# A change to a kernel

A Trainium2 kernel in raw Bass. Each change is traced through the code before it is run; then its result is given, and at the end why.

## The inputs

From the reference program:

~~~python
D_MODEL = 1024
BATCH = 1
SEQ = 512
DEPTH = 2
DEC_BATCH = 8
DEC_SEQ = 4
PAST_LEN = 256
PAGE_SIZE = 128
N_EVEN = (DEPTH + 1) // 2
N_ODD = DEPTH // 2
RET_HEADS = 4
RET_DK = 128
RET_DV = 128
RET_CHUNK = 128
RET_THETA = 10000.0
SG_GROUPS = 4
SG_CH = 128
SG_CHUNK = 128
RET_W = RET_HEADS * RET_DK
SG_W = SG_GROUPS * SG_CH
EVEN_IN = 4 * RET_W + 2 * SG_W
EVEN_OUT = RET_HEADS * RET_DV + SG_W
NSA_HEADS = 16
NSA_KV = 4
HEAD_DIM = D_MODEL // NSA_HEADS
NSA_REP = NSA_HEADS // NSA_KV
NSA_Q_W = NSA_HEADS * HEAD_DIM
NSA_KV_W = 6 * NSA_KV * HEAD_DIM
ODD_IN = NSA_Q_W + NSA_KV_W + 3 * NSA_HEADS
CMP_LEN = 32
CMP_STRIDE = 16
SEL_BLK = 64
SEL_TOPK = 16
SEL_QBLK = 64
WINDOW = 512
WIN_BLK = 128
ROPE_DIM = HEAD_DIM // 4
ROPE_THETA = 500000.0
ATTN_SCALE = HEAD_DIM ** -0.5
D_FF = ((8 * D_MODEL // 3 + 127) // 128) * 128
CONV_W = 3
EPS = 1e-6
NEG = -1e30
FORCE = 1e9
kernel_name = 'retnet_gmlp_nsa_convffn_hybrid_step'
~~~

The reference program's inputs, by name, type and shape:

~~~text
x_prompt: float32 [1, 512, 1024]
x_sample: float32 [8, 4, 1024]
state_ret: float32 [1, 8, 4, 128, 128]
cache_cmp: float32 [1, 20, 128, 2, 4, 64]
cache_sel: float32 [1, 20, 128, 2, 4, 64]
state_win: float32 [1, 8, 256, 2, 4, 64]
state_ffn: float32 [2, 8, 2, 5632]
page_table: int32 [8, 2]
norm_mix_pre: float32 [2, 1024]
norm_mix_post: float32 [2, 1024]
norm_ffn_pre: float32 [2, 1024]
norm_ffn_post: float32 [2, 1024]
e_w_in: float32 [1, 1024, 3072]
e_w_out: float32 [1, 1024, 1024]
e_sg_ln_g: float32 [1, 512]
e_sg_ln_b: float32 [1, 512]
e_sg_w: float32 [1, 4, 128, 128]
e_sg_b: float32 [1, 4, 128]
o_w_in: float32 [1, 1024, 2608]
o_w_out: float32 [1, 1024, 1024]
o_pe_k: float32 [1, 32, 64]
o_pe_v: float32 [1, 32, 64]
o_phi_k: float32 [1, 32, 64, 64]
o_phi_v: float32 [1, 32, 64, 64]
f_w_in: float32 [2, 1024, 5632]
f_conv_w: float32 [2, 3, 5632]
f_conv_b: float32 [2, 5632]
f_w_out: float32 [2, 2816, 1024]
~~~

## The kernel

This version passes the check below. Parts that the changes do not touch are left out, as marked.

~~~python
from contextlib import ExitStack
import numpy as np
import concourse.bass as bass
from concourse import mybir
F32 = mybir.dt.float32
F32R = mybir.dt.float32r
ALU = mybir.AluOpType
ACT = mybir.ActivationFunctionType
AX_X = mybir.AxisListType.X
P = 128
D = 1024
DC = D // P
SEQ, DB, DS = 512, 8, 4
NS = DB * DS
T = NS + SEQ
TH = T // 2
TQ = T // 4
NT = 1 + SEQ // P
RH, DK = 4, 128
FF = 2816
FH = FF // P // 2
G, R, HD = 4, 4, 64
# ... lines 23 to 28 stand in the diff
NBLK = (2 * DB + 1) * NCS
EPS = 1e-6
SCALE = HD ** -0.5
NEG = -1e30
BIG = 3e38
UNIT = 2048
THETA_E = 1.0 / (10000.0 ** np.linspace(0.0, 1.0, DK // 2))
THETA_O = 1.0 / (500000.0 ** (np.arange(0, 16, 2) / 16.0))
GAMMA = 1.0 - 2.0 ** (-5.0 - np.arange(RH))
def tile_start(t):
    return 0 if t == 0 else NS + P * (t - 1)
def shape_constants():
    pos = np.concatenate([np.tile(PAST + np.arange(DS), DB), np.arange(SEQ)]).astype(np.float64)
# ... lines 42 to 68 left out
    c["same_s"] = same.astype(np.float64)
    c["row_of_s"] = (np.arange(DS)[:, None] == (s % DS)[None, :]).astype(np.float64)
    c["batch_of"] = (s[:, None] // DS == np.arange(DB)[None, :]).astype(np.float64)
    c["ident"] = np.eye(P)
    sel = np.zeros((P, 4, P))
    for q in range(4):
        sel[32 * q, q] = 1
    c["spread"] = sel.reshape(P, -1)
    x = np.arange(SEQ)
    c["causal"] = np.where(x[None, :] - (SEQ - P) <= i[:, None], 0, NEG)
    cm, cv = np.zeros((P, 4, NCP)), np.zeros((P, 4, NCP))
    for t in range(4):
        ok = (np.arange(NCP) * 16 + 31)[None, :] <= (P * t + i)[:, None]
# ... lines 82 to 88 stand in the diff
    c["pair_of"] = pj.reshape(P, -1)
    return {k: np.ascontiguousarray(v, dtype=np.float32) for k, v in c.items()}
CONSTANTS = shape_constants()
# ... lines 92 to 97 left out
        for half in range(2):
# ... lines 99 to 114 left out
class Order:
    def __init__(self, eng, chain):
        self.eng, self.chain, self.count, self.last = eng, chain, {}, None
    def __call__(self, ins, sem=None):
        sem = self.chain if sem is None else sem
# ... lines 120 to 122 left out
    def wait(self):
        self.eng.wait_ge(*self.last)
def build_program(nc, a, o):
    with ExitStack() as ctx:
        sems = {}
        def sem(name):
            if name not in sems:
                sems[name] = ctx.enter_context(nc.semaphore(name))
            return sems[name]
        place = {"at": 16512}
        def sb(name, shape, dt=F32, at=None):
            size = int(np.prod(shape[1:])) * 4
            size = (size + 31) // 32 * 32
            off = place["at"] if at is None else at
            assert off + size <= nc.sbuf_usable_end, (name, off, size)
            t = nc.alloc_sbuf_tensor_at(name, shape, dt, offset=off)
            if at is None:
                place["at"] = off + size
            return t
        xT = sb("xT", [P, DC, T])
        hH, hL = sb("hH", [P, DC, T], F32R), sb("hL", [P, DC, T], F32R)
# ... lines 144 to 150 left out
        kcs = sb("kcs", [P, DB, 2, NCS])
        vcs = sb("vcs", [2 * NCS, DB, P])
        pe_bias = sb("pe_bias", [P, 2])
        rq, rr = sb("rq", [P, TQ]), sb("rr", [P, TQ])
        R0 = place["at"]
# ... lines 156 to 193 left out
        place["at"] = sin_at
        qds, inner_s = sb("qds", [P, RH, NS]), sb("inner_s", [NS, RH, NS])
        hsqs = [swp, cosE]
        place["at"] = R0
        xin = sb("xin", [P, NT, D])
        gin = sb("gin", [8, D])
        phiK, phiV = sb("phiK", [P, CL, P]), sb("phiV", [P, CL, P])
        cT = sb("cT", [P, 2, 2 * DB + 1, PAST])
        pages = sb("pages", [P, 4, 512])
        pe_in = sb("pe_in", [CL, 2, P])
        vct = sb("vct", [P, DB, 2, NCS], at=R0 + (DC + 2) * T * 4)
        place["at"] = R0
# ... lines 206 to 212 stand in the diff
        place["at"] = O1
        qTj, ksT, kwT = sb("qTj", [P, R, SEQ]), sb("ksT", [P, 2, SEQ]), sb("kwT", [P, 2, SEQ])
        sm, pr, pT = sb("sm", [P, 2, SEQ]), sb("pr", [P, 2, SEQ]), sb("pT", [P, 2, SEQ])
        causal = sb("causal_sb", [P, SEQ])
        cmask, cvalid = sb("cmask", [P, 4, NCP]), sb("cvalid", [P, 4, NCP])
# ... lines 218 to 236 stand in the diff
        b4, b5, b6, b7 = (misc[:, n, :] for n in range(4))
        scratch = nc.dram_tensor("gate_scratch", (NS, 16, 3), F32).ap()
        def halves(ap):
# ... lines 240 to 246 left out
        phase = sem("phase")
# ... lines 248 to 271 left out
        ret_ready, mixed, mix_ready = sem("ret_ready"), sem("mixed"), sem("mix_ready")
        rows_land, rows_turned, rows_ev = sem("rows_land"), sem("rows_turned"), sem("rows_ev")
        prev_set, tap0, conv_done, gelu_done = sem("prev_set"), sem("tap0"), sem("conv_done"), sem("gelu_done")
# ... lines 275 to 283 stand in the diff
        c_scored, c_sub, c_exped, c_ready, c_turned, c_ev = (sem("c_scored"), sem("c_sub"), sem("c_exped"), sem("c_ready"),
# ... lines 285 to 309 stand in the diff
        def unit_source(u):
            kind, layer, n, _ = UNITS[u]
            s = u % 2
# ... lines 313 to 341 left out
        def _(sp):
            for u in range(LAST_UNIT):
# ... lines 344 to 351 left out
                for dst, src in unit_source(u):
                    sp.dma_start(dst, src).then_inc(raw_ready[u % 2], 16)
        @block.tensor
        def _(pe):
            order = Order(pe, pe_c)
            def turn(out, in_, sem_=None, k=P, base=0):
                ins = pe.transpose(out, in_, ident[base:base + k, base:base + k])
                if sem_ is not None:
                    order(ins, sem_)
                return ins
# ... lines 362 to 364 left out
            def feature_chunk(u, j, nk, xh, xl, fill=None, ks=None):
# ... lines 366 to 368 left out
                for n_k, k in enumerate(ks or range(nk)):
                    if fill is not None:
                        pe.wait_ge(h_ready, DC * fill + n_k + 1)
                    at = k * width + (j * P if width == 256 else 0)
# ... lines 373 to 431 left out
            pe.wait_ge(page_ev, DB * NPG)
# ... lines 433 to 480 left out
            def sample_scores():
                pe.wait_ge(roped, 8)
                for h in range(RH):
                    turn(b6[0:NS, h * P:(h + 1) * P], kT[:, h, 0:NS], kns_turned if h == RH - 1 else None)
                for h in range(RH):
                    ins = pe.matmul(b7[0:NS, h * NS:(h + 1) * NS], kT[:, h, 0:NS], qT[:, h, 0:NS], start=True, stop=True)
                order(ins, ins_done)
# ... lines 488 to 527 left out
            for n in range(12):
# ... lines 529 to 533 left out
                else:
                    for j in range(2):
                        feature_chunk(u, j, DC, hH, hL)
                        if n >= 8 and j == 0:
                            if n == 8:
                                pe.wait_ge(mix_ready, NT)
# ... lines 540 to 551 left out
            for h in range(RH):
                pe.wait_ge(hsq, h + 1)
                for n in range(2):
                    ins = pe.matmul(gemm[last % 2][32 * h:32 * h + 32, n, 0:TH], mean_k[:, :], hsqs[h % 2][:, n * TH:(n + 1) * TH],
# ... lines 556 to 560 left out
            for h in range(RH):
                if h:
                    pe.wait_ge(ret_ready, h)
# ... lines 564 to 570 stand in the diff
                    for j in range(2):
                        feature_chunk(first + i, j, DC, hH, hL, fill if i == j == 0 else None, MIX_FIRST)
# ... lines 573 to 576 left out
            def rows_in_turned(layer):
                pe.wait_ge(rows_land, ROWS_LAND * (layer + 1))
                for i in range(FH):
# ... lines 580 to 582 left out
                    turn(b7[:, (i % 4) * P:(i % 4 + 1) * P], rows_in[:, i * P:(i + 1) * P],
# ... lines 584 to 630 left out
            for z in range(4):
                if z >= 2:
                    pe.wait_ge(cp_ev, z - 1)
# ... lines 634 to 637 left out
            pe.wait_ge(cp_ev, 4)
# ... lines 639 to 643 left out
            pe.wait_ge(cp_set, 2)
# ... lines 645 to 647 left out
            def scores(n):
                j, qt, g2, r, br = attention_unit(n)
# ... lines 650 to 675 left out
            def mix_values(n):
                j, qt, g2, r, br = attention_unit(n)
                g, grp = 2 * j + g2, n // 8
                pe.wait_ge(p_ev[n % 2], n // 2 + 1)
                if n % 8 == 0 and grp >= 2:
                    pe.wait_ge(o_lo, grp - 1)
# ... lines 682 to 690 left out
            for j in range(2):
                if j:
                    pe.wait_ge(c_ev, 8)
                for z in range(6):
                    n = 6 * j + z
                    if n >= 2:
                        pe.wait_ge(qk_ev, n - 1)
                    for t in range(4):
                        if z < R:
                            src = qN[:, t + 1, (j * R + z) * P:(j * R + z + 1) * P]
                        else:
                            src = kvN[:, t + 1, (2 * (z - 3)) * 256 + j * P:(2 * (z - 3)) * 256 + (j + 1) * P]
                        turn(misc[:, 2 + n % 2, t * P:(t + 1) * P], src, qk_turned if t == 3 else None)
                pe.wait_ge(qk_ev, 6 * (j + 1))
                for n in range(64 * j, 64 * j + 67):
                    if n < 64 * j + 64:
                        scores(n)
                    if 64 * j + 2 <= n < 64 * j + 66:
                        turn_probs(n - 2)
# ... lines 710 to 768 stand in the diff
            spread_rstd(6)
            ffn(1, 4, 7)
            finish_turn = range(DC)
            for m in finish_turn:
                pe.wait_ge(x_ready, DC * (FINAL_POST + 1))
                for half in range(2):
# ... lines 775 to 778 left out
                    for z, t in enumerate(tiles):
                        w = NS if t == 0 else P
                        turn(misc[0:w, n % 2, z * P:(z + 1) * P],
                             xT[:, m, tile_start(t):tile_start(t) + w], out_turned if z == len(tiles) - 1 else None)
        @block.scalar
        def _(act):
            order = Order(act, act_c)
            def activate(out, in_, func, sem_=None, **kw):
                order(act.activation(out, in_, func, **kw), sem_)
# ... lines 788 to 821 left out
            for n in range(DB * NPG):
                b, pg = n // NPG, n % NPG
# ... lines 824 to 830 left out
            def take_blocks(z):
# ... lines 832 to 834 left out
                activate((kcs, vct)[z][:, :, :, :].rearrange("p b j m -> p j b m"),
                         b7[:, 0:2 * DB * NCS].rearrange("p (j b m) -> p j b m", j=2, b=DB), ACT.Identity, cmp_ev,
                         bias=pe_bias[:, z:z + 1])
# ... lines 838 to 950 left out
            for n in range(11):
# ... lines 952 to 954 left out
                for t in range(NT):
                    c = FIRST_CHUNK[u] + t
                    ps = chunk_ready(c)[:, 0, :]
                    if what < 4:
                        activate(heads_of(t, what), ps[:, 0:256].rearrange("p (r d) -> p r d", r=R), ACT.Copy, evacuated[c % 2])
                    elif what < 10:
                        activate(kvN[:, t, (what - 4) * 256:(what - 3) * 256], ps[:, 0:256], ACT.Copy, evacuated[c % 2])
                    else:
                        activate(gN[:, t, :], ps[:, 0:48], ACT.Sigmoid, evacuated[c % 2])
            for z in range(4):
                act.wait_ge(cp_turned, z + 1)
                activate(cPT[:, z, :], misc[:, z % 2, :], ACT.Copy, cp_ev)
            act.wait_ge(cp_done, 2)
            for z in range(2):
# ... lines 969 to 975 stand in the diff
                keys = (qt + 1) * P
                act.wait_ge(masked, n + 1)
                if n >= 2:
                    act.wait_ge(p_turned, n - 1)
                activate(pr[:, n % 2, 0:keys], sm[:, n % 2, 0:keys], ACT.Exp, exped, bias=negmax[:, n % 2:n % 2 + 1], scale=-1.0,
                         accum_out=rsum[:, n % 2:n % 2 + 1])
                if n % 8 == 0:
                    act.wait_ge(c_sub, n // 8 + 1)
                    activate(cs[:, :, :], cs[:, :, :], ACT.Exp, c_exped, scale=SCALE)
# ... lines 985 to 998 left out
            def heads_hi(grp):
                j, qt, g2, _, _ = attention_unit(8 * grp)
                act.wait_ge(v_done, 8 * (grp + 1))
                c0 = 2 * (2 * j + g2)
                activate(hH[:, c0:c0 + 2, NS + qt * P:NS + (qt + 1) * P], misc[:, grp % 2, 0:2 * P].rearrange("p (c q) -> p c q", c=2), ACT.Copy, o_hi)
            for j in range(2):
                for z in range(6):
# ... lines 1006 to 1009 left out
                    activate(qTj[:, z, :] if z < R else (ksT, kwT)[z - R][:, j, :], misc[:, 2 + n % 2, :], ACT.Copy, qk_ev)
                for n in range(64 * j, 64 * j + 67):
# ... lines 1012 to 1015 left out
                    if n >= 64 * j + 3:
                        if (n - 3) % 8 == 1 and n - 3 > 64 * j + 8:
# ... lines 1018 to 1058 stand in the diff
            norm_fill(3, 4)
            ffn(1, 7)
            for n in range(2 * DC):
                m, half = n // 2, n % 2
                act.wait_ge(out_turned, n + 1)
                if half == 0:
                    activate(yout[0:NS, 0, m * P:(m + 1) * P], misc[0:NS, 0, 0:P], ACT.Copy)
                    activate(yout[:, 1, m * P:(m + 1) * P], misc[:, 0, P:2 * P], ACT.Copy, out_ev)
                else:
                    activate(yout[:, 2:5, m * P:(m + 1) * P], misc[:, 1, 0:3 * P].rearrange("p (t f) -> p t f", t=3), ACT.Copy, out_ev)
        @block.vector
        def _(dve):
# ... lines 1071 to 1093 left out
            def residual(n):
# ... lines 1095 to 1102 left out
                order.wait()
# ... lines 1104 to 1116 left out
            def layer_norm():
# ... lines 1118 to 1121 left out
                order.wait()
                order(dve.tensor_reduce(lns[:, 3, :], allx, AX_X, ALU.add))
                order.wait()
                order(dve.tensor_scalar(lns[:, 0, :], lns[:, 3, :], -1.0 / P, None, ALU.mult))
                order.wait()
                order(dve.tensor_tensor(allx, allx, per_group(0), ALU.add))
                for t in range(NT):
                    order.wait()
                    order(dve.tensor_tensor(lnt[:, :], svn[:, t, :], svn[:, t, :], ALU.mult))
                    order.wait()
                    order(dve.tensor_reduce(lns[:, 1, 4 * t:4 * t + 4], by4(lnt[:, :]), AX_X, ALU.add),
                          ln_var if t == NT - 1 else None)
            def layer_norm_scaled():
# ... lines 1135 to 1139 left out
                order.wait()
                order(dve.tensor_tensor(allx, allx, per_group(3), ALU.mult))
                for op, vec in ((ALU.mult, lng), (ALU.add, lnb)):
                    order.wait()
                    order(dve.tensor_tensor(svn[:, :, :], svn[:, :, :], vec[:, :].unsqueeze(1).to_broadcast([P, NT, 512]), op),
                          svn_ready if vec is lnb else None)
            def rope(c, what, j):
                rc = 2 * what + j
                dst, h = (qT, rc) if what < 2 else (kT, rc - 4)
                scale = 1.0 if what < 2 else DK ** -0.5
# ... lines 1150 to 1153 left out
                order.wait()
# ... lines 1155 to 1175 left out
            def sample_scores():
                dve.wait_ge(kns_turned, 1)
                order(dve.tensor_tensor(kNs[:, :, :], by4(b6[0:NS, :]), kdec[0:NS, 4:8].unsqueeze(2).to_broadcast([NS, 4, P]), ALU.mult), ks_ready)
                order(dve.tensor_tensor(qds[:, :, :], qT[:, :, 0:NS], qdecs[:, :, :], ALU.mult), qds_ready)
                dve.wait_ge(ins_done, 1)
                order(dve.tensor_tensor(inner_s[:, :, :], b7[0:NS, 0:4 * NS].rearrange("p (h i) -> p h i", h=4), decs[:, :, :], ALU.mult), ins_ready)
# ... lines 1182 to 1255 left out
            def ffn(layer):
                first = F0 if layer == 0 else F1
                for half in range(2):
                    for i in range(FH):
                        u, e = first + half * (FH + DC) + i, (2 * layer + half) * FH + i
                        U = up[e % 2]
                        for j in range(2):
# ... lines 1263 to 1265 left out
                            order.wait()
# ... lines 1267 to 1292 left out
            order.wait()
            meet(dve, order, 2)
            for n in range(11):
# ... lines 1296 to 1298 left out
                if what in (4, 6, 8, 0, 1, 2, 3):
# ... lines 1300 to 1302 left out
                    if what < 4:
                        x = qN[:, :, (what // 2) * 512:(what // 2) * 512 + 512].rearrange("p t (r g d) -> p t r g d", r=R, g=2)[:, :, :, what % 2, :]
                    else:
                        x = kvN[:, :, (what - 4) * 256:(what - 3) * 256].rearrange("p t (g d) -> p t g d", g=G)
                    x1, x2 = x[:, :, :, 0:8], x[:, :, :, 8:16]
                    ta, tb, tc, td = (rt[:, z, :].rearrange("p (t h d) -> p t h d", t=NT, h=4) for z in range(4))
                    cos = cosO[:, :, :].unsqueeze(2).to_broadcast([P, NT, 4, 8])
                    sin = sinO[:, :, :].unsqueeze(2).to_broadcast([P, NT, 4, 8])
                    for dst, p1, p2 in ((ta, x1, cos), (tb, x2, sin), (tc, x2, cos), (td, x1, sin)):
                        order(dve.tensor_tensor(dst, p1, p2, ALU.mult))
                    order.wait()
# ... lines 1314 to 1325 stand in the diff
                keys = (qt + 1) * P
                dve.wait_ge(s_done, n + 1)
                if n >= 2:
                    dve.wait_ge(exped, n - 1)
                order(dve.tensor_tensor_reduce(sm[:, n % 2, 0:keys], gemm[0][:, n % 2, 0:keys], causal[:, SEQ - keys:SEQ], -SCALE, BIG,
                                               ALU.add, ALU.min, negmax[:, n % 2:n % 2 + 1]), masked)
                if n % 8 == 0:
# ... lines 1333 to 1336 left out
                    order(dve.tensor_tensor(cs[:, :, :], b6[:, 0:R * NCP].rearrange("p (r m) -> p r m", r=R),
                                            cmask[:, qt, :].unsqueeze(1).to_broadcast([P, R, NCP]), ALU.add))
                    order.wait()
                    order(dve.tensor_reduce(cmx[:, :], cs[:, :, :], AX_X, ALU.max))
                    order.wait()
                    order(dve.tensor_tensor(cs[:, :, :], cs[:, :, :], cmx[:, :].unsqueeze(2).to_broadcast([P, R, NCP]), ALU.subtract), c_sub)
            def scale(n):
                j, qt, g2, r, br = attention_unit(n)
# ... lines 1345 to 1348 left out
                order.wait()
                gate = gN[:, qt + 1, (br + 1) * 16 + g * R + r:(br + 1) * 16 + g * R + r + 1]
                order(dve.tensor_scalar(pr[:, n % 2, 0:keys], pr[:, n % 2, 0:keys], rscale[:, n % 2:n % 2 + 1], gate, ALU.mult, ALU.mult), scaled)
                if n % 8 == 0:
                    dve.wait_ge(c_exped, n // 8 + 1)
                    order(dve.tensor_reduce(crs[:, 0, :], cs[:, :, :], AX_X, ALU.add))
                    order.wait()
                    order(dve.tensor_tensor(cs[:, :, :], cs[:, :, :], cvalid[:, qt, :].unsqueeze(1).to_broadcast([P, R, NCP]), ALU.mult))
                    order(dve.reciprocal(crs[:, 1, :], crs[:, 0, :]))
                    order.wait()
                    order(dve.tensor_tensor(crs[:, 0, :], crs[:, 1, :], gN[:, qt + 1, g * R:(g + 1) * R], ALU.mult))
                    order.wait()
# ... lines 1361 to 1369 left out
            def heads_lo(grp):
                j, qt, g2, _, _ = attention_unit(8 * grp)
                dve.wait_ge(o_hi, grp + 1)
                c0 = 2 * (2 * j + g2)
                cols = slice(NS + qt * P, NS + (qt + 1) * P)
                order(dve.tensor_tensor(hL[:, c0:c0 + 2, cols], misc[:, grp % 2, 0:2 * P].rearrange("p (c q) -> p c q", c=2),
                                        hH[:, c0:c0 + 2, cols].bitcast(F32), ALU.subtract), o_lo)
            dve.wait_ge(b_in, BIN_LOADS)
            for j in range(2):
                for n in range(64 * j, 64 * j + 67):
                    if n >= 64 * j + 3:
                        take_probs(n - 3)
                    if 64 * j + 1 <= n < 64 * j + 65:
                        scale(n - 1)
                    if n < 64 * j + 64:
                        mask(n)
                    if n >= 64 * j + 3:
                        if (n - 3) % 8 == 1 and n - 3 > 64 * j + 8:
                            heads_lo((n - 3) // 8 - 1)
# ... lines 1389 to 1395 stand in the diff
            dve.wait_ge(z_exped, 1)
            order(dve.tensor_reduce(rss[:, :, 2], css[:, :, :], AX_X, ALU.add))
            order.wait()
            order(dve.reciprocal(rsc[:, :, 2], rss[:, :, 2]))
            order.wait()
            dve.wait_ge(gs_in, GS_LOADS)
            order(dve.tensor_tensor(rsc[:, :, 2], rsc[:, :, 2], gS[:, :, 0], ALU.mult))
            order.wait()
            order(dve.tensor_tensor(css[:, :, :], css[:, :, :], rsc[:, :, 2].unsqueeze(2).to_broadcast([P, DB, NCS]), ALU.mult))
            order.wait()
            for j in range(2):
                order(dve.tensor_tensor(cpb[:, :, j, :], css[:, :, :], pair_of[:, j, :].unsqueeze(1).to_broadcast([P, DB, NCS]), ALU.mult),
                      z_ready if j else None)
            for b in range(DB):
# ... lines 1410 to 1427 stand in the diff
            norm_fill(6, 4)
            ffn(1)
            residual(7)
        @block.gpsimd
        def _(pool):
            order = Order(pool, pool_c)
            for dst, src in ((ident[:, :], a["ident"]), (spread[:, :, :], a["spread"].rearrange("p (q m) -> p q m", q=4)),
                             (xin[0:NS, 0, :], a["x_sample"].rearrange("b s d -> (b s) d")),
                             (xin[:, 1:NT, :], a["x_prompt"][0].rearrange("(t p) d -> p t d", p=P)),
                             (gin[0:2, :], a["norm_mix_pre"]), (gin[2:4, :], a["norm_mix_post"]),
                             (gin[4:6, :], a["norm_ffn_pre"]), (gin[6:8, :], a["norm_ffn_post"])):
                pool.dma_start(dst, src).then_inc(loads, 16)
            order(pool.memset(mean_d[:, :], 1.0 / D), consts)
# ... lines 1441 to 1446 left out
            def load_page(n):
                if n >= 4:
                    pool.wait_ge(page_turned, n - 3)
                page = pool.value_load(a["page_table"][n // NPG:n // NPG + 1, n % NPG:n % NPG + 1], min_val=0, max_val=N_POOL - 1)
                pool.dma_start(pages[:, n % 4, :], a["cache_cmp"][0, page].rearrange("t z g d -> t (z g d)")).then_inc(page_in[n % 4], 16)
# ... lines 1452 to 1458 left out
            for dst, src in ((decay[:, :, :], by4(a["decay"])), (decs[:, :, :], by4(a["decay_s"])),
# ... lines 1460 to 1465 left out
                pool.dma_start(dst, src).then_inc(e_in, 16)
# ... lines 1467 to 1483 left out
            def ffn(layer):
# ... lines 1485 to 1489 left out
                order.wait()
# ... lines 1491 to 1523 left out
            for dst, src in ((cosO[:, :, :], a["cos_odd"].rearrange("p (t d) -> p t d", t=NT)),
                             (sinO[:, :, :], a["sin_odd"].rearrange("p (t d) -> p t d", t=NT))):
                pool.dma_start(dst, src).then_inc(o_in, 16)
            for phi in (phiK2, phiV2):
                order(pool.memset(phi[:, :, :], 0.0))
            order.wait()
# ... lines 1530 to 1533 left out
            pool.dma_start(win_out[:, 0:PAST, :], a["state_win"][0].rearrange("b s z g d -> b s (z g d)")).then_inc(rows_out_done, 16)
            pool.wait_ge(o_ropes, 7)
            for br, name in enumerate(("cmp_rows", "sel_rows", "win")):
                dst = o[f"{name}_prompt"][0, 0].rearrange("(t p) z g d -> p t (z g d)", p=P)
                pool.dma_start(dst, kvN[:, 1:NT, 512 * br:512 * br + 512]).then_inc(rows_out_done, 16)
                if br < 2:
                    dst = o[f"{name}_sample"][0].rearrange("b s z g d -> (b s) (z g d)")
                    pool.dma_start(dst, kvN[0:NS, 0, 512 * br:512 * br + 512]).then_inc(rows_out_done, 16)
                else:
                    for b in range(DB):
                        pool.dma_start(win_out[b, PAST:KS, :], kvN[DS * b:DS * (b + 1), 0, 512 * br:512 * br + 512]).then_inc(rows_out_done, 16)
# ... lines 1545 to 1549 left out
                pool.dma_start(scratch[:, :, e], gN[0:NS, 0, 16 * e:16 * e + 16], allow_slow_non_contiguous=True).then_inc(gates_out, 16)
            meet(pool, order, 3)
# ... lines 1552 to 1576 stand in the diff
            pool.dma_start(o["y_sample"].rearrange("b s d -> (b s) d"), yout[0:NS, 0, :]).then_inc(out_stored, 16)
            pool.dma_start(o["y_prompt"][0].rearrange("(t p) d -> p t d", p=P), yout[:, 1:NT, :]).then_inc(out_stored, 16)
# ... lines 1579 to 1584 left out
N_POOL = (DB * NPG * 5 + 3) // 4
ODD_LOADS = 16 * 6
BIN_LOADS = 16 * 3
ROWS_OUT = 16 * (1 + 3 + 2 + DB)
GS_LOADS = 16 * (G * R + 2)
# ... lines 1590 to 1615 left out
~~~

## The check

Each version is built for the chip and then run in the instruction-level simulator with its race detector on. The run must end, and the outputs must be finite and agree with the reference within bounds. A version can fail by a data race, a semaphore race, a deadlock, NaN or inf, wrong values, a read of memory that it has not written, or a refusal by the build. The simulator fills memory that was never written with NaN and refuses most reads of bytes that still belong to an earlier tile.

## Change 1, to the kernel above

~~~diff
--- before.py
+++ after.py
@@ -23,6 +23,7 @@
 PAST, PAGE = 256, 128
 NPG = PAST // PAGE
 KS = PAST + DS
+KW = PAST + NS
 NCP = (SEQ - 32) // 16 + 1
 NCS = (PAST + DS - 32) // 16 + 1
 CL = 32
@@ -82,7 +83,10 @@
         cm[:, t], cv[:, t] = np.where(ok, 0, NEG), ok
     c["cmp_mask"], c["cmp_valid"] = cm.reshape(P, -1), cv.reshape(P, -1)
     n = i % 4
-    c["mask_s"] = np.concatenate([np.zeros((P, PAST)), np.where(np.arange(DS)[None, :] <= n[:, None], 0, NEG)], 1)
+    new = np.full((P, DB, DB, DS), NEG)
+    for b in range(DB):
+        new[:, b, b, :] = np.where(np.arange(DS)[None, :] <= n[:, None], 0, NEG)
+    c["mask_new"] = new.reshape(P, -1)
     pj = np.zeros((P, 2, NCS))
     for j in range(2):
         pj[:, j] = ((i // 64) == j)[:, None]
@@ -206,7 +210,6 @@
         qN, kvN, gN = sb("qN", [P, NT, D]), sb("kvN", [P, NT, 3 * 512]), sb("gN", [P, NT, 48])
         cosO, sinO, rt = sb("cosO", [P, NT, 8]), sb("sinO", [P, NT, 8]), sb("rt", [P, 4, NT * 32])
         kcP, vcP, vcPt = sb("kcP", [P, 2, NCP]), sb("vcP", [NCP, 2, P]), sb("vcPt", [P, 2, NCP])
-        qS = sb("qS", [P, DB, 2, 32])
         O1 = place["at"]
         phiK2, phiV2 = sb("phiK2", [P, CL, P]), sb("phiV2", [P, CL, P])
         cPT = sb("cPT", [P, 4, SEQ])
@@ -218,19 +221,18 @@
         cs, cmx, cpT = sb("cs", [P, R, NCP]), sb("cmx", [P, R]), sb("cpT", [NCP, R, P])
         negmax, rsum, rscale = sb("negmax", [P, 2]), sb("rsum", [P, 2]), sb("rscale", [P, 2])
         crs = sb("crs", [P, 2, R])
+        qS = sb("qS", [P, DB, 2, 2, 32])
+        gS, mask_new, pair_of = sb("gS", [P, DB, 3]), sb("mask_new_sb", [P, DB, NS]), sb("pair_of_sb", [P, 2, NCS])
+        mask_s = sb("mask_s", [P, 2, KW])
+        rows0 = sb("rows0", [P, 2, 2, NPG, 512], at=R0)
+        rows1 = sb("rows1", [P, 2, 2, NPG, 512], at=R0 + (NT * D + 1536) * 4)
+        row_slot = [rows0[:, 0], rows0[:, 1], rows1[:, 0], rows1[:, 1]]
         place["at"] = O1
-        rowsb = sb("rowsb", [P, 2, 2, NPG, 512], at=R0)
-        newb = sb("newb", [DS, 2, 2, 512])
-        kTs = sb("kTs", [P, 2, 2, KS])
-        mask_s, pair_of = sb("mask_s_sb", [P, KS]), sb("pair_of_sb", [P, 2, NCS])
-        sms, prs, pTs = sb("sms", [P, 2, KS]), sb("prs", [P, 2, KS]), sb("pTs", [P, 2, 3, P])
+        kTs = sb("kTs", [P, 2, 2, 2, KW])
+        sms, prs, pTs = sb("sms", [P, 2, 2, KW]), sb("prs", [P, 2, 2, KW]), sb("pTs", [P, 2, 3, P])
         css, csm, cpb = sb("css", [P, DB, NCS]), sb("csm", [P, DB]), sb("cpb", [P, DB, 2, NCS])
         cpTs = sb("cpTs", [2 * NCS, DB, P])
-        oc = sb("oc", [P, DB, HD])
-        gS = sb("gS", [P, DB, 3])
         nms, rss, rsc = sb("nms", [P, DB, 2]), sb("rss", [P, DB, 3]), sb("rsc", [P, DB, 3])
-        oacc = sb("oacc", [P, 2, HD])
-        oSt = sb("oSt", [P, DC, NS])
         yout = sb("yout", [P, NT, D], at=R0 + DC * T * 4 + 64)
         gemm = [ctx.enter_context(nc.psum_tensor(f"gemm{n}", [P, 2, 512], F32)) for n in range(2)]
         misc = ctx.enter_context(nc.psum_tensor("misc", [P, 4, 512], F32))
@@ -275,9 +277,9 @@
         gated_ready, act_hi, act_ready = sem("gated_ready"), sem("act_hi"), sem("act_ready")
         tail_set, tail_turned, tail_ev, rows_stored = sem("tail_set"), sem("tail_turned"), sem("tail_ev"), sem("rows_stored")
         o_in, o_ropes = sem("o_in"), sem("o_ropes")
-        cp_turned, cp_ev, cp_done, cp_set, vp_turned, vp_ev = (sem("cp_turned"), sem("cp_ev"), sem("cp_done"), sem("cp_set"),
-                                                               sem("vp_turned"), sem("vp_ev"))
-        qs_turned, qs_zero, qs_ev = sem("qs_turned"), sem("qs_zero"), sem("qs_ev")
+        cp_turned, cp_ev, cp_done, cp_set, vp_turned = (sem("cp_turned"), sem("cp_ev"), sem("cp_done"), sem("cp_set"),
+                                                               sem("vp_turned"))
+        qs_turned = sem("qs_turned")
         qk_turned, qk_ev = sem("qk_turned"), sem("qk_ev")
         s_done, masked, exped, scaled, p_turned = sem("s_done"), sem("masked"), sem("exped"), sem("scaled"), sem("p_turned")
         p_ev, v_done = [sem("p_ev0"), sem("p_ev1")], sem("v_done")
@@ -285,25 +287,33 @@
                                                              sem("c_turned"), sem("c_ev"))
         o_hi, o_lo = sem("o_hi"), sem("o_lo")
         rows_out_done, gates_out, gs_in, b_in = sem("rows_out_done"), sem("gates_out"), sem("gs_in"), sem("b_in")
-        row_in = [sem("row_in0"), sem("row_in1")]
+        row_in = [sem(f"row_in{n}") for n in range(4)]
         z_scored, z_sub, z_exped, z_ready, z_turned, z_ev = (sem("z_scored"), sem("z_sub"), sem("z_exped"), sem("z_ready"),
                                                              sem("z_turned"), sem("z_ev"))
         ks_turned, ks_ev, ss_done, s_masked, s_exped, s_scaled = (sem("ks_turned"), sem("ks_ev"), sem("ss_done"), sem("s_masked"),
                                                                   sem("s_exped"), sem("s_scaled"))
-        ps_turned, ps_ev, os_done, os_ev, ot_turned, ot_ev = (sem("ps_turned"), sem("ps_ev"), sem("os_done"), sem("os_ev"),
-                                                              sem("ot_turned"), sem("ot_ev"))
+        ps_turned, ps_ev, os_done, m_set, kn_turned, kn_ev = (sem("ps_turned"), sem("ps_ev"), sem("os_done"), sem("m_set"),
+                                                              sem("kn_turned"), sem("kn_ev"))
         out_turned, out_ev, out_stored = sem("out_turned"), sem("out_ev"), sem("out_stored")
         RS = misc[:, 1:3, 0:TH]
         N_BAR = 4
         MIX_FIRST = (4, 5, 6, 7, 0, 1, 2, 3)
         block = ctx.enter_context(nc.Block())
-        def meet(eng, order, n):
+        def meet(eng, order, n, wait=True):
             order(eng.drain(), phase)
-            eng.wait_ge(phase, N_BAR * (n + 1))
+            if wait:
+                eng.wait_ge(phase, N_BAR * (n + 1))
         FILL_AFTER = [0, E_OUT, F0, O_IN, F1]
         NORM_GAIN = [0, 2, 4, 6, 1, 3, 5, 7]
         def heads_of(t, g):
             return qN[:, t, (g // 2) * 512:(g // 2) * 512 + 512].rearrange("p (r g d) -> p r g d", r=R, g=2)[:, :, g % 2, :]
+        def sample_heads(z):
+            j, g2, r2 = z // 4, (z // 2) % 2, z % 2
+            c0 = 2 * (2 * j + g2)
+            src = gemm[1][64 * g2:64 * g2 + 64, :, :].rearrange("p a (b j g r n) -> p (a b) j g r n", b=4, j=2, g=2, n=DS)
+            def dst(h):
+                return h[64 * r2:64 * r2 + 64, c0:c0 + 2, 0:NS].rearrange("p c (b n) -> p c b n", b=DB)
+            return dst, src[:, :, j, g2, r2:r2 + 3:2, :].rearrange("p b c n -> p c b n")
         def attention_unit(n):
             grp, w = n // 8, n % 8
             return grp // 8, (grp % 8) // 2, grp % 2, w // 2, w % 2
@@ -564,7 +574,7 @@
                 for n in range(2):
                     ins = pe.matmul(misc[:, 2 + n, 0:TH], spread[:, h, :], kT[:, 1, n * TH:(n + 1) * TH], start=True, stop=True)
                 order(ins, hspread)
-            meet(pe, order, 1)
+            meet(pe, order, 1, wait=False)
             def project_out(first, fill, n):
                 for i in range(4):
                     unit(first + i)
@@ -710,59 +720,72 @@
                     if n >= 64 * j + 3:
                         mix_values(n - 3)
             meet(pe, order, 4)
+            def rows_turn(b):
+                pe.wait_ge(row_in[b % 4], 48 * (b // 4 + 1))
+                for br in range(2):
+                    n = 2 * b + br
+                    if b:
+                        pe.wait_ge(ks_ev, n - 1)
+                    for j in range(2):
+                        for pg in range(NPG):
+                            ins = turn(misc[:, br, (2 * j + pg) * P:(2 * j + pg + 1) * P], row_slot[b % 4][:, br, pg, j * P:(j + 1) * P])
+                    order(ins, ks_turned)
+            def sample_scores(b):
+                for br in range(2):
+                    n = 2 * b + br
+                    pe.wait_ge(ks_ev, n + 1)
+                    if b:
+                        pe.wait_ge(s_masked, n - 1)
+                    for j in range(2):
+                        ins = pe.matmul(gemm[0][64 * j:64 * j + 64, br, 0:KW], qS[:, b, j, :, :],
+                                        kTs[:, b % 2, br, j, :], start=True, stop=True)
+                    order(ins, ss_done)
+            for z in range(4):
+                turn(misc[:, 2, z * NS:(z + 1) * NS], kvN[0:NS, 0, (2 * (z // 2) + 2) * 256 + (z % 2) * P:(2 * (z // 2) + 2) * 256 + (z % 2 + 1) * P],
+                     kn_turned if z == 3 else None, k=NS)
             for b in range(DB):
-                for g in range(G):
-                    ins = pe.matmul(gemm[1][32 * g:32 * g + 32, 0, b * NCS:(b + 1) * NCS], qS[64 * (g % 2):64 * (g % 2) + 64, b, g // 2, :],
-                                    kcs[64 * (g % 2):64 * (g % 2) + 64, b, g // 2, :], start=True, stop=True)
+                for j in range(2):
+                    ins = pe.matmul(gemm[0][64 * j:64 * j + 64, 0, b * NCS:(b + 1) * NCS], qS[:, b, j, :, :], kcs[:, b, j, :], start=True, stop=True)
             order(ins, z_scored)
+            rows_turn(0)
+            pe.wait_ge(kn_ev, 2)
+            pe.wait_ge(z_sub, 1)
+            sample_scores(0)
             pe.wait_ge(z_ready, 1)
             for b in range(DB):
                 turn(gemm[1][0:2 * NCS, b // 4, (b % 4) * P:(b % 4 + 1) * P], cpb[:, b, :, :].rearrange("p j m -> p (j m)"),
                      z_turned if b == DB - 1 else None)
-            pe.wait_ge(z_ev, 1)
             for b in range(DB):
-                pe.wait_ge(row_in[b % 2], 64 * (b // 2 + 1))
-                for br in range(2):
-                    n = 2 * b + br
-                    if n:
-                        pe.wait_ge(ks_ev, n)
-                    for j in range(2):
-                        for pg in range(NPG):
-                            turn(misc[:, j, pg * P:(pg + 1) * P], rowsb[:, b % 2, br, pg, j * P:(j + 1) * P])
-                        turn(misc[:, j, PAST:KS], newb[0:DS, b % 2, br, j * P:(j + 1) * P], ks_turned if j else None, k=DS)
-                    pe.wait_ge(ks_ev, n + 1)
-                    if n >= 2:
-                        pe.wait_ge(s_masked, n - 1)
-                    for g in range(G):
-                        half = slice(64 * (g % 2), 64 * (g % 2) + 64)
-                        ins = pe.matmul(gemm[0][32 * g:32 * g + 32, br, 0:KS], qS[half, b, g // 2, :], kTs[half, br, g // 2, :], start=True, stop=True)
-                    order(ins, ss_done)
+                if b + 1 < DB:
+                    rows_turn(b + 1)
                 for br in range(2):
                     n = 2 * b + br
                     pe.wait_ge(s_scaled, n + 1)
-                    if n >= 2:
-                        pe.wait_ge(ps_ev, 2 * (n - 1))
+                    if b:
+                        pe.wait_ge(ps_ev, 2 * b)
                     for kt in range(3):
-                        w = P if kt < 2 else DS
-                        turn(misc[0:w, 2 + br, kt * P:(kt + 1) * P], prs[:, br, kt * P:kt * P + w], ps_turned if kt == 2 else None)
-                pe.wait_ge(ps_ev, 4 * (b + 1))
-                if b:
-                    pe.wait_ge(os_ev, b)
-                for g in range(G):
-                    out = gemm[1][32 * g:32 * g + 32, 0, 0:HD]
+                        w = P if kt < 2 else NS
+                        turn(misc[0:w, 2 + br, kt * P:(kt + 1) * P], prs[:, b % 2, br, kt * P:kt * P + w], ps_turned if kt == 2 else None)
+                if b + 1 < DB:
+                    sample_scores(b + 1)
+                if b == 0:
+                    pe.wait_ge(z_ev, 1)
+                pe.wait_ge(ps_ev, 2 * (b + 1))
+                for j in range(2):
+                    at = (b % 4) * P + 64 * j
+                    out = gemm[1][:, b // 4, at:at + 64]
                     for br in range(2):
                         for kt in range(3):
-                            k = P if kt < 2 else DS
-                            v = (rowsb[:, b % 2, br, kt, :] if kt < 2 else newb[0:DS, b % 2, br, :])[:, 256 + g * HD:256 + (g + 1) * HD]
-                            pe.matmul(out, pTs[0:k, br, kt, 32 * g:32 * g + 32], v, start=(br == 0 and kt == 0), stop=False)
-                    ins = pe.matmul(out, cpTs[:, b, 32 * g:32 * g + 32], vcs[:, b, (g % 2) * HD:(g % 2 + 1) * HD], start=False, stop=True)
+                            k = P if kt < 2 else NS
+                            if kt < 2:
+                                v = row_slot[b % 4][:, br, kt, 256 + j * P:256 + (j + 1) * P]
+                            else:
+                                v = kvN[0:NS, 0, (2 * br + 3) * 256 + j * P:(2 * br + 3) * 256 + (j + 1) * P]
+                            pe.matmul(out, v, pTs[0:k, br, kt, 64 * j:64 * j + 64], start=(br == 0 and kt == 0), stop=False)
+                    ins = pe.matmul(out, vcs[:, b, :], cpTs[:, b, 64 * j:64 * j + 64], start=False, stop=True)
                 order(ins, os_done)
-                pe.wait_ge(os_ev, b + 1)
-                if b:
-                    pe.wait_ge(ot_ev, 2 * b)
-                turn(gemm[1][0:HD, 1, 0:P], oacc[:, b % 2, :], ot_turned)
-            meet(pe, order, 5)
-            pe.wait_ge(o_lo, 17)
+            meet(pe, order, 5, wait=False)
+            pe.wait_ge(o_lo, 16 + 8)
             project_out(O_OUT, None, 5)
             for m in range(DC):
                 square_sum(6, m, sqm)
@@ -969,7 +992,7 @@
                 activate((kcP, vcPt)[z][:, :, :], b7[:, z * 2 * NCP:(z + 1) * 2 * NCP].rearrange("p (j m) -> p j m", j=2),
                          ACT.Identity, cp_set, bias=pe_bias[:, z:z + 1])
             act.wait_ge(vp_turned, 1)
-            activate(vcP[:, :, :], b4[0:NCP, 0:2 * P].rearrange("p (j e) -> p j e", j=2), ACT.Copy, vp_ev)
+            activate(vcP[:, :, :], b4[0:NCP, 0:2 * P].rearrange("p (j e) -> p j e", j=2), ACT.Copy)
             meet(act, order, 3)
             def exps(n):
                 _, qt, _, _, _ = attention_unit(n)
@@ -1018,41 +1041,43 @@
                             heads_hi((n - 3) // 8 - 1)
                 heads_hi(8 * j + 7)
             meet(act, order, 4)
+            def take_keys(b):
+                for br in range(2):
+                    n = 2 * b + br
+                    act.wait_ge(ks_turned, n + 1)
+                    if b >= 2:
+                        act.wait_ge(ss_done, n - 3)
+                    activate(kTs[:, b % 2, br, :, 0:PAST], misc[:, br, :].rearrange("p (j t) -> p j t", j=2), ACT.Copy, ks_ev)
+            def sample_exps(b):
+                for br in range(2):
+                    n = 2 * b + br
+                    act.wait_ge(s_masked, n + 1)
+                    if b >= 2:
+                        act.wait_ge(ps_turned, n - 3)
+                    activate(prs[:, b % 2, br, :], sms[:, b % 2, br, :], ACT.Exp, s_exped, bias=nms[:, b, br:br + 1], scale=-1.0, accum_out=rss[:, b, br:br + 1])
+            act.wait_ge(kn_turned, 1)
+            for slot in range(2):
+                activate(kTs[:, slot, :, :, PAST:KW], misc[:, 2, 0:4 * NS].rearrange("p (e j t) -> p e j t", e=2, j=2), ACT.Copy, kn_ev)
+            take_keys(0)
             act.wait_ge(z_sub, 1)
             activate(css[:, :, :], css[:, :, :], ACT.Exp, z_exped, scale=SCALE)
+            sample_exps(0)
             act.wait_ge(z_turned, 1)
             activate(cpTs[:, :, :], gemm[1][0:2 * NCS, :, :].rearrange("p a (b e) -> p (a b) e", b=4), ACT.Copy, z_ev)
             for b in range(DB):
-                for br in range(2):
-                    n = 2 * b + br
-                    act.wait_ge(ks_turned, n + 1)
-                    if n >= 2:
-                        act.wait_ge(ss_done, n - 1)
-                    activate(kTs[:, br, :, :], misc[:, 0:2, 0:KS], ACT.Copy, ks_ev)
-                for br in range(2):
-                    n = 2 * b + br
-                    act.wait_ge(s_masked, n + 1)
-                    if n >= 2:
-                        act.wait_ge(ps_turned, n - 1)
-                    activate(prs[:, br, :], sms[:, br, :], ACT.Exp, s_exped, bias=nms[:, b, br:br + 1], scale=-1.0, accum_out=rss[:, b, br:br + 1])
-                for br in range(2):
-                    n = 2 * b + br
-                    act.wait_ge(ps_turned, n + 1)
-                    if b:
-                        act.wait_ge(os_done, b)
-                    activate(pTs[:, br, 0:2, :], misc[:, 2 + br, 0:2 * P].rearrange("p (k q) -> p k q", k=2), ACT.Copy, ps_ev)
-                    activate(pTs[0:DS, br, 2, :], misc[0:DS, 2 + br, 2 * P:3 * P], ACT.Copy, ps_ev)
-                act.wait_ge(os_done, b + 1)
-                if b >= 2:
-                    act.wait_ge(ot_turned, b - 1)
-                activate(oacc[:, b % 2, :], gemm[1][:, 0, 0:HD], ACT.Copy, os_ev)
-                act.wait_ge(ot_turned, b + 1)
-                for half in range(2):
-                    src = gemm[1][0:HD, 1, 0:P].rearrange("p (g r n) -> p g r n", g=G, n=DS)
-                    activate(oSt[64 * half:64 * half + 64, :, DS * b:DS * (b + 1)].rearrange("p (g r) n -> p g r n", g=G),
-                             src[:, :, half:half + 3:2, :], ACT.Copy, ot_ev)
-            order.wait()
-            activate(hH[:, :, 0:NS], oSt[:, :, :], ACT.Copy, o_hi)
+                if b + 1 < DB:
+                    take_keys(b + 1)
+                act.wait_ge(ps_turned, 2 * (b + 1))
+                if b:
+                    act.wait_ge(os_done, b)
+                activate(pTs[:, :, 0:2, :], misc[:, 2:4, 0:2 * P].rearrange("p e (k q) -> p e k q", k=2), ACT.Copy, ps_ev)
+                activate(pTs[0:NS, :, 2, :], misc[0:NS, 2:4, 2 * P:3 * P], ACT.Copy, ps_ev)
+                if b + 1 < DB:
+                    sample_exps(b + 1)
+            act.wait_ge(os_done, DB)
+            for z in range(8):
+                dst, src = sample_heads(z)
+                activate(dst(hH), src, ACT.Copy, o_hi)
             meet(act, order, 5)
             project_out(O_OUT, 5)
             next_squares(6, 2, sqm)
@@ -1314,12 +1339,15 @@
                     order(dve.tensor_tensor(x1, ta, tb, ALU.subtract))
                     order(dve.tensor_tensor(x2, tc, td, ALU.add), o_ropes)
                     order.wait()
-            order(dve.memset(qS[:, :, :, :], 0.0))
+            dve.wait_ge(cp_done, 2)
+            order(dve.memset(qS[:, :, :, :, :], 0.0))
             dve.wait_ge(qs_turned, 1)
             order.wait()
             for j in range(2):
-                order(dve.tensor_copy(qS[:, :, j, 0:16].rearrange("p b (r n) -> p r b n", r=R),
-                                      b6[:, j * P:(j + 1) * P].rearrange("p (r b n) -> p r b n", r=R, b=DB)), qs_ev)
+                for g2 in range(2):
+                    half = slice(64 * g2, 64 * g2 + 64)
+                    order(dve.tensor_copy(qS[half, :, j, g2, 0:16].rearrange("p b (r n) -> p r b n", r=R),
+                                          b6[half, j * P:(j + 1) * P].rearrange("p (r b n) -> p r b n", r=R, b=DB)))
             meet(dve, order, 3)
             def mask(n):
                 _, qt, _, _, _ = attention_unit(n)
@@ -1389,7 +1417,7 @@
                 heads_lo(8 * j + 7)
             meet(dve, order, 4)
             dve.wait_ge(z_scored, 1)
-            cpsum = gemm[1][:, 0, 0:DB * NCS].rearrange("p (b m) -> p b m", b=DB)
+            cpsum = gemm[0][:, 0, 0:DB * NCS].rearrange("p (b m) -> p b m", b=DB)
             order(dve.tensor_reduce(csm[:, :], cpsum, AX_X, ALU.max))
             order.wait()
             order(dve.tensor_tensor(css[:, :, :], cpsum, csm[:, :].unsqueeze(2).to_broadcast([P, DB, NCS]), ALU.subtract), z_sub)
@@ -1410,18 +1438,21 @@
                 for br in range(2):
                     n = 2 * b + br
                     dve.wait_ge(ss_done, n + 1)
-                    if n >= 2:
-                        dve.wait_ge(s_exped, n - 1)
-                    order(dve.tensor_tensor_reduce(sms[:, br, :], gemm[0][:, br, 0:KS], mask_s[:, :], -SCALE, BIG, ALU.add, ALU.min,
+                    dve.wait_ge(m_set, b + 1)
+                    if b >= 2:
+                        dve.wait_ge(s_exped, n - 3)
+                    order(dve.tensor_tensor_reduce(sms[:, b % 2, br, :], gemm[0][:, br, 0:KW], mask_s[:, b % 2, :], -SCALE, BIG, ALU.add, ALU.min,
                                                    nms[:, b, br:br + 1]), s_masked)
                 for br in range(2):
                     n = 2 * b + br
                     dve.wait_ge(s_exped, n + 1)
                     order(dve.reciprocal(rsc[:, b, br:br + 1], rss[:, b, br:br + 1]))
                     order.wait()
-                    order(dve.tensor_scalar(prs[:, br, :], prs[:, br, :], rsc[:, b, br:br + 1], gS[:, b, br + 1:br + 2], ALU.mult, ALU.mult), s_scaled)
-            dve.wait_ge(o_hi, 17)
-            order(dve.tensor_tensor(hL[:, :, 0:NS], oSt[:, :, :], hH[:, :, 0:NS].bitcast(F32), ALU.subtract), o_lo)
+                    order(dve.tensor_scalar(prs[:, b % 2, br, :], prs[:, b % 2, br, :], rsc[:, b, br:br + 1], gS[:, b, br + 1:br + 2], ALU.mult, ALU.mult), s_scaled)
+            for z in range(8):
+                dve.wait_ge(o_hi, 16 + z + 1)
+                dst, src = sample_heads(z)
+                order(dve.tensor_tensor(dst(hL), src, dst(hH).bitcast(F32), ALU.subtract), o_lo)
             meet(dve, order, 5)
             project_out(O_OUT)
             residual(5)
@@ -1552,25 +1583,36 @@
             for dst, src in ((causal[:, :], a["causal"]), (cmask[:, :, :], by4(a["cmp_mask"])), (cvalid[:, :, :], by4(a["cmp_valid"]))):
                 pool.dma_start(dst, src).then_inc(b_in, 16)
             pool.wait_ge(gates_out, 48)
-            pool.wait_ge(rows_out_done, ROWS_OUT)
-            pool.wait_ge(b_in, BIN_LOADS)
-            meet(pool, order, 4)
             order(pool.memset(gS[:, :, :], 0.0))
+            order(pool.memset(mask_s[:, :, :], 0.0))
             order.wait()
             for g in range(G):
                 for r in range(R):
                     at = 32 * g + DS * r
                     pool.dma_start(gS[at:at + DS, :, :], scratch.rearrange("(b n) h e -> n h b e", b=DB)[:, g * R + r, :, :]).then_inc(gs_in, 16)
-            for dst, src in ((mask_s[:, :], a["mask_s"]), (pair_of[:, :, :], a["pair_of"].rearrange("p (j m) -> p j m", j=2))):
+            for dst, src in ((mask_new[:, :, :], a["mask_new"].rearrange("p (b m) -> p b m", b=DB)),
+                             (pair_of[:, :, :], a["pair_of"].rearrange("p (j m) -> p j m", j=2))):
                 pool.dma_start(dst, src).then_inc(gs_in, 16)
+            pool.wait_ge(gs_in, GS_LOADS)
+            def load_rows(b):
+                for pg in range(NPG):
+                    page = pool.value_load(a["page_table"][b:b + 1, pg:pg + 1], min_val=0, max_val=N_POOL - 1)
+                    pool.dma_start(row_slot[b % 4][:, 0, pg, :], a["cache_sel"][0, page].rearrange("t z g d -> t (z g d)")).then_inc(row_in[b % 4], 16)
+                pool.dma_start(row_slot[b % 4][:, 1, :, :], a["state_win"][0, b].rearrange("(q t) z g d -> t q (z g d)", q=NPG)).then_inc(row_in[b % 4], 16)
+            pool.wait_ge(qk_ev, 12)
+            for b in range(2):
+                load_rows(b)
+            pool.wait_ge(rows_out_done, ROWS_OUT)
+            pool.wait_ge(b_in, BIN_LOADS)
+            meet(pool, order, 4)
             for b in range(DB):
                 if b >= 2:
-                    pool.wait_ge(os_done, b - 1)
-                for pg in range(NPG):
-                    page = pool.value_load(a["page_table"][b:b + 1, pg:pg + 1], min_val=0, max_val=N_POOL - 1)
-                    pool.dma_start(rowsb[:, b % 2, 0, pg, :], a["cache_sel"][0, page].rearrange("t z g d -> t (z g d)")).then_inc(row_in[b % 2], 16)
-                pool.dma_start(rowsb[:, b % 2, 1, :, :], a["state_win"][0, b].rearrange("(q t) z g d -> t q (z g d)", q=NPG)).then_inc(row_in[b % 2], 16)
-                pool.dma_start(newb[:, b % 2, :, :], kvN[DS * b:DS * (b + 1), 0, 512:1536].rearrange("s (e w) -> s e w", e=2)).then_inc(row_in[b % 2], 16)
+                    pool.wait_ge(s_masked, 2 * (b - 1))
+                order(pool.tensor_copy(mask_s[:, b % 2, PAST:KW], mask_new[:, b, :]), m_set)
+                if b + 2 < DB:
+                    if b >= 2:
+                        pool.wait_ge(os_done, b - 1)
+                    load_rows(b + 2)
             meet(pool, order, 5)
             ffn(1)
             pool.wait_ge(out_ev, 2 * DC)
~~~

### Trace

1. The diff in order.
- `KW` = 288 and a per-batch `mask_new`.
- `qS` grows to [P,8,2,2,32] and moves past `crs`, with `gS`, `mask_new`, `pair_of` and `mask_s`.
- `rows0`/`rows1` give four row slots over `qN`/`kvN`. `kTs`, `sms` and `prs` are doubled. `newb`, `oacc`, `oSt` and `oc` go.
- `vp_ev`, `qs_ev`, `os_ev` and `ot_ev` go; `row_in[4]`, `m_set` and `kn_*` arrive.
- PE meets 1 and 5 lose their wait.
- `sample_heads` is added, and the PE, ACT, DVE and Pool sample loops are rebuilt.

2. Placement from O1: `qTj`, `ksT`, `kwT` take 16384 bytes; `sm`, `pr`, `pT` 12288; `causal` 2048; the masks 1024; `cs` 512; `cmx` 32; `cpT` 2048; three small ones 96; `crs` 32. `qS` therefore covers 34464 to 38560, over `cPT` (32768 to 40960). Can the memset destroy `cPT`? `dve.wait_ge(cp_done, 2)` stands before it, the same count ACT takes for the finished compression outputs. The neighbours from 38560 to 42112 are written by Pool after its meet 3. The new sample tensors from O1 need 28128 bytes, below `qS`. O1 itself drops 2048, so the end (old O1 + 40064) is below the old `cPT` end.

3. Row slots. `rows0` is R0 to R0+16384, inside `qN` (20480). `rows1` starts at 20480+6144, which is `kvN[:,1]`, and ends at 43008. Slots 2 and 3 load after meet 4, when the prompt values and the row stores are finished. `kvN[:,0]` survives for the new tokens. Load 4 into slot 0 comes at Pool b=2 after `os_done` 1; load 7 comes at b=5 after `os_done` 4, the last read of slot 3. Each load makes three DMAs, 48, and PE waits 48 or 96. The early slots close.

4. New keys. z=0..3 transposes [32,128] from columns 512, 640, 1024 and 1152, the selected and window keys, into bank 2 of `misc`. ACT copies them into both `kTs` slots. PE waits `kn_ev` 2 before the first score, and that also frees bank 2 for the probability transposes.

5. Key turns. At b=0 there is no wait, after meet 4. At b=1, n=2 waits `ks_ev` 1, the evacuation of bank 0, and n=3 waits 2. At b=7 it is 13 and 14. ACT at b=2 waits `ss_done` 1 and 2, the readers of the same `kTs` slot. Layout `(2j+pg)*128` agrees with `(j t)`, t=256.

6. Scores. `qS[:, b, j, :, :]` is [128,64], with the opposite 64-partition half zero. The output row is 64j+32g2+4r+n, the row `gS` uses. The moving operand is [128,288] and fits one bank. Compressed scores in `gemm[0]` bank 0 are consumed before `pe.wait_ge(z_sub, 1)` lets `sample_scores(0)` write. Later units wait `s_masked` n-1, the previous reader of that bank.

7. Masks. The first 256 columns of `mask_s` are zero by memset. Pool copies 32 columns per b. At b=2 it waits `s_masked` 2, both reads of slot 0; at b=7 it waits 12. DVE waits `m_set` b+1. `mask_new[:, b]` leaves only batch b's causal keys open, matching the `kvN` row order 4b+n. `gs_in` is awaited before the first copy.

8. Probabilities. ACT's write of `prs` slot b%2 waits `ps_turned` n-3, and DVE's write of `sms` waits `s_exped` n-3; both name unit n-4. `ps_ev` rises by two per b: PE waits 2b before rewriting banks 2 and 3, and 2(b+1) before the products. `pTs` is rewritten after `os_done` b. The 32-partition third part is written before it is read.

9. Is there a cycle? PE issues `sample_scores(0)` before waiting `z_ready`; DVE gives `z_ready` after `z_exped` and then masks; ACT runs `z_exped`, then `sample_exps(0)`, then waits `z_turned`. In the loop, PE turns b+1, ACT evacuates it, PE turns the probabilities of b, ACT copies them. Pool's `os_done` b-1 wait concerns a product two batches back. Every chain advances, up to b=7 where the b+1 work is skipped.

10. Products. `v` [k,128] against `pTs` [k,64] gives [128,64] at column 128(b%4)+64j of bank b//4. Groups run one after another, so a `start` clears only bits of finished groups; the Trainium skill's PSUM page says data stays. PE waits `z_ev` before overwriting the turned `cpb`. `vcs[:, b, :]` with the `pair_of`-masked `cpTs` keeps only pair j.

11. `sample_heads`: 512 columns divide as b4 j2 g2 r8 n4. Slice r2:r2+3:2 takes heads r2 and r2+2, landing in chunks c0 and c0+1, half r2, as the head order requires. DVE's inputs are one PSUM and one SBUF tensor, so the different SBUF-input start rule does not apply. `o_lo` reaches 24.

12. Bank use there: after `o_hi` 17, DVE reads `gemm[1]` partitions 0-63 for z=0 while ACT may read the same banks and partitions for z=1. Both are reads, so no byte changes underneath. The Trainium skill's PSUM page nevertheless counts read with read in one bank × quadrant as a collision, and no printed wait holds ACT back. Whether the check flags two reads is not settled by the code; values are unaffected in a model that tracks bytes. This stays open.

13. Meets without a wait. At 5, PE still needs `o_lo` 24, which follows all ACT and DVE reads of `gemm`; `ps_ev` 16 frees `misc`. At 1, the printed `fill` argument gates chunks by `h_ready`, though the E_OUT call is not printed. Can PE's later increment satisfy another engine's barrier? Between meets 1 and 2 PE passes FFN 0, which needs work that ACT, DVE and Pool do after meet 1. So the phase counts stay distinct.

14. Removed waits. `vcP` and `qS` are written before meet 3 and read after it, and the drains carry that order. The DVE memset of `qS` is followed by `order.wait()` before the copies.

15. Weighing: slots, counts, masks and layouts all close. The riskiest new access is the read of `gemm[1]` by both ACT and DVE in `sample_heads`; `os_done` 8, the `o_hi` counts and `o_lo` 24 order every write around it, but not read against read. The forecast is a pass, with a bank conflict as the main alternative.

Verdict before the run: it passes the check (chance of passing: 70 in 100).

### Result

The version failed with a data race.

~~~text
PsumBankConflict: PSUM bank conflict (core 0): DVE READ(gemm1) and the earlier Activation READ(gemm1) both use PSUM bank 2, partitions 0-31, and nothing orders them: the earlier instruction is Activation instruction #842 and engine DVE is only synchronized with Activation instructions through #837.
Prior Instruction I-15713 : ACT Activation out=[dt.float32r@hH_50_set+280704:[[4352, 64], [544, 2], [1, 32]]] in=[dt.float32@gemm1_set+68:[[1024, 64], [8, 2], [128, 8], [1, 4]], 0, 1, 0] func=ActivationFunctionType.Copy  update:S[o_hi]++1
Current Instruction I-19011 : DVE TensorTensor wait:S[o_hi]>=17 out=[dt.float32r@hL_51_set:[[4352, 64], [544, 2], [1, 32]]] in=[dt.float32@gemm1_set:[[1024, 64], [8, 2], [128, 8], [1, 4]], dt.float32@hH_50_set:[[4352, 64], [544, 2], [1, 32]]] op=AluOpType.subtract  update:S[o_lo]++1
~~~

## Trying a fix

Step 12 left this fault open. Activation #842 is the `sample_heads` copy for z=5 (`gemm1_set+68`: 64j + 4r2). DVE's z=0 subtract waits only `o_hi` 17, Activation #837. Both read bank 2, partitions 0-31; DVE must wait for all eight copies.

~~~diff
--- before.py
+++ after.py
@@ -1451,5 +1451,5 @@
                     order(dve.tensor_scalar(prs[:, b % 2, br, :], prs[:, b % 2, br, :], rsc[:, b, br:br + 1], gS[:, b, br + 1:br + 2], ALU.mult, ALU.mult), s_scaled)
             for z in range(8):
-                dve.wait_ge(o_hi, 16 + z + 1)
+                dve.wait_ge(o_hi, 16 + 8)
                 dst, src = sample_heads(z)
                 order(dve.tensor_tensor(dst(hL), src, dst(hH).bitcast(F32), ALU.subtract), o_lo)
~~~

ACT raises `o_hi` to 16 for the prompt groups and by eight more here, without waiting on `o_lo`, so 24 is reachable. Every ACT read of `gemm[1]` then precedes DVE's reads, and PE's `o_lo` 24 covers both. No space or other count changes. The remaining risk is a later fault hidden by this stop, in the output projection behind PE's waitless meet 5, or wrong sample values. Chance of passing: 85 in 100.

The patched version passed the check.

The run confirms that the shared wait cures the fault; the patched version was not run on a chip. "DVE must wait for all eight copies" is too strong: z=6 and z=7 read partitions 64-127, so z=0 and z=1 need only `o_hi` 22. The overlap of the two engines' splits is given up. "Without waiting on `o_lo`" fits the eight copies, but prompt groups reach `pe.wait_ge(o_lo, grp - 1)` through `v_done`, without a cycle.

## Why change 1 failed

The Trainium skill's PSUM page requires an order between two engines on one bank × 32-partition quadrant, read against read included. It measured a ScalarE read with a VectorE read raising the collision and returning wrong data, so overlap on a chip could do harm. Before the change, DVE took its sample input from `oSt` in SBUF, and only ACT read those PSUM results. This kernel on a chip: not run.

The trace in hindsight. Step 12 found the pair of engines and that no wait held ACT back, then left it open: "Both are reads, so no byte changes underneath". The page it cited reports wrong data from such reads, which was reason to count the unordered pair as a fault; "values are unaffected" holds only for a model that tracks bytes. The printed check lists a data race and does not say whether two reads of one bank count as one; the run shows that they do. Step 15 therefore ranked a reached fault below a pass.

Step 12 paired DVE z=0 with ACT z=1. That pair is unordered too, but the copy named by the message is a later one.

Step 2's total for the new sample tensors is wrong. `kTs` 9216, `sms` and `prs` 4608 each, `pTs` 3072, `css` 480, `csm` 32, `cpb` 960, `cpTs` 4096, `nms` 64, `rss` and `rsc` 96 each make 27328 bytes, not 28128. The conclusion, below `qS` at 34464, stands.

To carry over. When a change makes two engines access PSUM, list each pair of accesses that share a bank and a 32-partition quadrant and require an order, even between reads. A per-item semaphore covers the matching item and those before it, not the later ones the first engine is already reading.
